# A change to a kernel

A Trainium2 kernel in raw Bass. Each change is traced through the code before it is run; then its result is given, and at the end why.

## The inputs

From the reference program:

~~~python
D_MODEL = 1024
BATCH = 1
SEQ = 512
DEPTH = 1
DEC_BATCH = 8
DEC_SEQ = 1
PAST_LEN = 2048
PAGE_SIZE = 128
HEAD_DIM = 64
D_MIX = D_MODEL
GROUP_W = D_MIX // 4
C_CONV = GROUP_W
H_NSA = GROUP_W // HEAD_DIM
H_MOBA = GROUP_W // HEAD_DIM
C_POOL = GROUP_W
CONV_W = 31
L_CMP = 32
CMP_STRIDE = 16
L_SEL = 64
N_SEL = 16
WINDOW = 512
MOBA_BLOCK = 256
MOBA_TOPK = 3
POOL_WINDOWS = (2, 4, 8, 16)
POOL_GROUPS = len(POOL_WINDOWS)
POOL_GW = C_POOL // POOL_GROUPS
POOL_MAX = max(POOL_WINDOWS)
D_FF = 4 * D_MODEL
ALPHA = (2 * DEPTH) ** 0.25
BETA = (8 * DEPTH) ** -0.25
LN_EPS = 1e-5
Q_CHUNK = 64
WIN_QBLOCK = 128
ATTN_SCALE = HEAD_DIM ** -0.5
N_CONV_IN = 2 * C_CONV
N_NSA_Q = H_NSA * HEAD_DIM
N_NSA_KV = 6 * HEAD_DIM
N_NSA_G = 3 * H_NSA
N_MOBA_IN = 3 * H_MOBA * HEAD_DIM
N_POOL_IN = C_POOL
N_IN = N_CONV_IN + N_NSA_Q + N_NSA_KV + N_NSA_G + N_MOBA_IN + N_POOL_IN
IN_SPLITS = tuple(int(s) for s in np.cumsum([N_CONV_IN, N_NSA_Q, N_NSA_KV, N_NSA_G, N_MOBA_IN]))
~~~

The reference program's inputs, by name, type and shape:

~~~text
x_prompt: float32 [1, 512, 1024]
x_sample: float32 [8, 1, 1024]
cache_moba_kv: float32 [1, 160, 128, 2, 4, 64]
cache_nsa_kv: float32 [1, 160, 128, 4, 64]
state_nsa_win: float32 [1, 8, 512, 2, 64]
state_conv: float32 [1, 8, 30, 256]
state_pool: float32 [1, 8, 15, 256]
page_table: int32 [8, 16]
w_in: float32 [1, 1024, 2188]
conv_dw: float32 [1, 31, 256]
conv_dw_b: float32 [1, 256]
conv_ln_g: float32 [1, 256]
conv_ln_b: float32 [1, 256]
conv_pw: float32 [1, 256, 256]
nsa_cmp_pos: float32 [1, 2, 32, 64]
nsa_cmp_w1: float32 [1, 2, 2048, 64]
nsa_cmp_w2: float32 [1, 2, 64, 64]
pool_w: float32 [1, 4, 64, 64]
pool_scale: float32 [1, 256]
w_out: float32 [1, 1024, 1024]
ln1_g: float32 [1, 1024]
ln1_b: float32 [1, 1024]
w_up: float32 [1, 1024, 4096]
w_down: float32 [1, 4096, 1024]
ln2_g: float32 [1, 1024]
ln2_b: float32 [1, 1024]
~~~

## The kernel

This version passes the check below. Parts that the changes do not touch are left out, as marked.

~~~python
import concourse.bass as bass
from concourse import mybir
from contextlib import ExitStack
import numpy as np
F32 = mybir.dt.float32
F32R = mybir.dt.float32r
BF16 = mybir.dt.bfloat16
I32 = mybir.dt.int32
ALU = mybir.AluOpType
ACT = mybir.ActivationFunctionType
AX = mybir.AxisListType
P = 128
D = 1024
KT = D // P
# ... lines 15 to 20 stand in the diff
NCHUNK = 128
NCMP = NCHUNK - 1
NCMP_P = T // 16 - 1
NSELB = 33
CW = 31
ALPHA = 2.0 ** 0.25
# ... lines 27 to 31 left out
S_CMP, S_Q, S_KSEL, S_KWIN, S_V, S_GATE, S_CA, S_CG, S_PO, S_MQ, S_MK, S_MV = 0, 1, 3, 4, 5, 6, 7, 9, 11, 13, 15, 17
NSLOT = 19
PANEL_SLOT = [S_CMP, S_CA, S_CA + 1, S_CG, S_CG + 1, S_Q, S_Q + 1, S_PO, S_PO + 1, S_MQ, S_MQ + 1,
              S_GATE, S_KSEL, S_V, S_MK, S_MK + 1, S_MV, S_MV + 1]
NSA_PANEL = PANEL_SLOT.index(S_Q + 1)
N_IN_PANELS = len(PANEL_SLOT)
GATE_PANEL = PANEL_SLOT.index(S_GATE)
NGATE = 12
# ... lines 40 to 42 left out
OUT0 = N_IN_PANELS
FFN = []
for _kind, _g in (("up", 0), ("up", 1), ("down", 0), ("up", 2), ("down", 1), ("up", 3), ("down", 2), ("down", 3)):
    FFN += [(_kind, _g, _n) for _n in range(KT)]
FF0 = OUT0 + KT
N_PANELS = FF0 + len(FFN)
# ... lines 49 to 53 left out
V_DW, V_DWB, V_CG, V_CB, V_PS, V_G1, V_B1, V_G2, V_B2, V_POS, V_W2, V_PW, V_PO = (
    0, 62, 64, 66, 68, 70, 78, 86, 94, 102, 134, 198, 710)
NVEC = 966
# ... lines 57 to 66 left out
    kind, t, j = COLS[n]
# ... lines 68 to 76 left out
def timeline():
    tl = [("load_x", 0), ("load_panel", 1), ("load_small", 0), ("load_panel", 2), ("load_w1", 0)]
    tl += [("split", 0)]
    tl += [("xsplit", k) for k in range(KT)]
    def panel(i, mid=()):
        out = []
        if i + 1 < N_PANELS and i + 1 != OUT0:
            out.append(("split", i + 1))
        if i + NRAW < N_PANELS and (i >= OUT0 or i + NRAW < OUT0):
            out.append(("load_panel", i + NRAW))
        out.append(("mm", i))
        out += list(mid)
        out.append(("evac", i))
        return out
# ... lines 91 to 105 left out
    M = lambda lo, hi: [s for u in range(lo, hi) for s in (("mu", u), ("mp", u - 1))]
# ... lines 107 to 109 left out
    for i in range(N_IN_PANELS):
# ... lines 111 to 144 left out
        if i == 14:
            tl += [("csc", 0), ("zcols", 0), ("win", 0), ("mu", 0)]
    tl += [("out_z", 0)]
# ... lines 148 to 152 left out
    for b in range(B + 1):
        side += [PAD] * PADS[4] + [("spv", b)] + ([("load_panel", OUT0 + b - 1)] if 1 <= b <= NRAW else [])
    side += [("split", OUT0), ("mpv", 0), ("fin", 0)]
    groups = [[("row", NR0 + n)] for n in range(NR - NR0)]
    groups[0].append(("lse", 0))
    for n in range(NC + 1):
        groups.append(([("cq", n)] if n < NC else []) + ([("lse", 1)] if n == 1 else [])
                      + ([("cv", n - 1)] if n else []) + ([("ao", out_of(n - 1))] if n and COL_LAST[n - 1] else []))
# ... lines 161 to 175 stand in the diff
        ACC.append(("mm", _s[1]))
    if _s[0] in ("pool", "cmean", "cvar"):
        ACC.append(_s)
    if _s[0] == "cpw":
# ... lines 180 to 193 stand in the diff
    return sum(reader(k) == r for k in ACC[:ACC_NO[key] + 1])
USES = [[], [], [], []]
for _s in [s for s in TL if s[0] in ("zrow", "vrow", "csc", "ctr", "cimp", "win", "mu", "mp", "stat", "back", "spv", "mpv", "fin", "lse")]:
    _k, _n = _s
    _banks = {"csc": (0,), "ctr": (1,), "cimp": (0, 1), "win": (0, 1), "back": (0, 1), "fin": (0, 1)}.get(_k, ())
# ... lines 199 to 216 left out
def build(nc, a, o):
    ctx = ExitStack()
    with ctx:
        def sem(name):
            return ctx.enter_context(nc.semaphore(name))
        at = [16512]
        def place(name, shape, dt=F32, offset=None):
            size = 4
            for s in shape[1:]:
                size *= s
            if offset is None:
                offset = at[0]
                at[0] += (size + 31) // 32 * 32
            return nc.alloc_sbuf_tensor_at(name, shape, dt, offset=offset)
        o_xres = at[0]
        xres = place("xres", [P, KT, NT])
        o_op = at[0]
        opH = place("opH", [P, KT, NT], F32R)
        opL = place("opL", [P, KT, NT], F32R)
# ... lines 236 to 239 left out
        o_z = at[0]
# ... lines 241 to 248 left out
        winV = place("winV", [P, B, 4, HD], F32, o_a + 8192)
        PT = place("PT", [P, 2, 2, T], F32, o_a + 16384)
        moba_hi = place("moba_hi", [P, 2, 4, 512], F32, o_a + 24576)
# ... lines 252 to 265 stand in the diff
        pa = place("pa", [P, T], F32, o_m + 10496)
        pb = place("pb", [P, NT], F32, o_m + 12544)
        sp = place("sp", [P, 2, B, 16], F32, o_m + 14624)
# ... lines 269 to 276 left out
        vec = place("vec", [P, NVEC])
# ... lines 278 to 290 left out
        bias = place("bias", [P, 1])
# ... lines 292 to 300 left out
        mean1024 = place("mean1024", [P, P])
# ... lines 302 to 304 left out
        epsc = onesc[:, 1:2]
# ... lines 306 to 332 left out
        psum = ctx.enter_context(nc.psum_tensor("psum", [P, 8, 512], F32))
        def acc(key):
            p = PAIR[ACC_NO[key]]
            return psum[:, 2 * p:2 * p + 2, :]
        def read(eng, key):
            eng.wait_ge(acc_read[reader(key)], nread(key))
        def bank_read(eng, k, step):
            eng.wait_ge(bfree[k], nth(k, step) + 1)
        raw_in = [sem(f"raw_in{i}") for i in range(NRAW)]
        xk_in = [sem(f"x_in{k}") for k in range(KT)]
        x_in, small_in, w1_in, ids_in = sem("x_in"), sem("small_in"), sem("w1_in"), sem("ids_in")
        nsa_in = [sem(f"nsa_in{i}") for i in range(2)]
        moba_in = [sem(f"moba_in{i}") for i in range(4)]
        win_in, selv_in, state_in = sem("win_in"), sem("selv_in"), sem("state_in")
        out_state, out_z, out_y, out_early, out_conv, out_rows = (
            sem("out_state"), sem("out_z"), sem("out_y"), sem("out_early"), sem("out_conv"), sem("out_rows"))
        xh_done, xl_done = sem("xh_done"), sem("xl_done")
        h_done, l_done, mm_done = sem("h_done"), sem("l_done"), sem("mm_done")
        acc_read = [sem("acc_read_by_scalar"), sem("acc_read_by_vector")]
        const_done = sem("const_done")
        vch, ach, pch, vtap, vln = sem("vector_chain"), sem("scalar_chain"), sem("gpsimd_chain"), sem("tap_done"), sem("ln_scaled")
        bias_in = sem("bias_in")
        xc_done, cmp_mm, cmp_t1, cmp_u, cmp_th, hid_done, kv_mm, kc_done = (
            sem("xc_done"), sem("cmp_mm"), sem("cmp_t1"), sem("cmp_u"), sem("cmp_th"), sem("hid_done"), sem("kv_mm"), sem("kc_done"))
# ... lines 357 to 387 stand in the diff
        def _(sp_):
            def load_panel(i):
                if i >= NRAW:
                    sp_.wait_ge(l_done, i - NRAW + 1)
                if OUT0 <= i < OUT0 + NRAW:
                    sp_.wait_ge(spv_mm, i - OUT0 + 1)
# ... lines 394 to 401 left out
            def load_unit(q):
                for p, v in enumerate(pages(q * 4, 4)):
                    sp_.dma_start(moba_ring[q % 4][:, p, :],
                                  a["moba_pages"][bass.ds(v, 1)].rearrange("a p n -> (a p) n")).then_inc(moba_in[q % 4], 16)
            for kind, n, *part in TL:
                if kind == "load_panel":
                    load_panel(n)
                elif kind == "load_x" and n == 0:
                    for k in range(KT):
                        sp_.dma_start(xres[:, k, :], a["xT"][:, k, :]).then_inc(xk_in[k], 16)
                        if k == 0:
                            load_panel(0)
                elif kind == "load_small":
                    sp_.dma_start(page_ids[:, :], a["page_table"]).then_inc(ids_in, 16)
                    sp_.dma_start(cst[:, :], a["consts"]).then_inc(small_in, 16)
                    sp_.dma_start(vec[:, :], a["vecs"]).then_inc(small_in, 16)
# ... lines 418 to 442 left out
                elif kind == "out_conv":
# ... lines 444 to 446 left out
                    sp_.wait_ge(pool_d, 1)
                    sp_.dma_start(o["pool_sample"], sp[:, :, :, :]).then_inc(out_conv, 16)
                elif kind == "load_lo":
                    sp_.wait_ge(conv_done, 1)
                    sp_.wait_ge(cpw_mm, 2)
                    sp_.wait_ge(pool_mm, 2)
# ... lines 453 to 455 left out
                elif kind == "out_z":
                    read(sp_, ("mm", N_IN_PANELS - 1))
                    sp_.dma_start(o["z_ksel"], zT[0:HD, S_KSEL, :]).then_inc(out_z, 16)
                    sp_.dma_start(o["z_kwin"], zT[0:HD, S_KWIN, :]).then_inc(out_z, 16)
                    sp_.dma_start(o["z_v"], zT[:, S_V, :]).then_inc(out_z, 16)
                    sp_.dma_start(o["z_moba"], zT[:, S_MK:S_MK + 4, :]).then_inc(out_z, 16)
# ... lines 462 to 465 left out
                elif kind == "mp" and n + 4 < MU:
                    sp_.wait_ge(mp_mm, n + 1)
                    load_unit(n + 4)
                elif kind == "selv" and n % 2 == 0:
                    if n == 0:
                        sp_.wait_ge(mm_done, N_IN_PANELS)
                    for p, v in enumerate(pages(4 * n, 4), 4 * n):
                        sp_.dma_start(selV[p // PAGES][:, p % PAGES, :],
                                      a["selv_pages"][bass.ds(v, 1)].rearrange("a p n -> (a p) n")).then_inc(selv_in, 16)
                elif kind == "stat" and n == 0:
                    sp_.wait_ge(mp_mm, MU - 3)
                    for p, v in enumerate(pages((B - 1) * PAGES, PAGES)):
                        sp_.dma_start(selV[B - 1][:, p, :],
                                      a["selv_pages"][bass.ds(v, 1)].rearrange("a p n -> (a p) n")).then_inc(selv_in, 16)
                elif kind == "load_x" and n == 1:
                    sp_.wait_ge(st_mm, B)
# ... lines 482 to 490 stand in the diff
            sp_.wait_ge(out_early, 32)
            sp_.wait_ge(out_conv, 48)
# ... lines 493 to 495 left out
        def _(pe):
            mm = nc.tensor.matmul
            def acc_wait(key):
                n = ACC_NO[key]
# ... lines 500 to 505 stand in the diff
            def panel(i, q=0, parts=1):
                key = ("mm", i)
                out = acc(key)
                if q == 0:
                    acc_wait(key)
                    pe.wait_ge(l_done, i + 1)
                M = P
                if i < N_IN_PANELS:
                    xh, xl = opH, opL
                    if i == GATE_PANEL:
                        M = NGATE
                elif i < FF0:
                    xh, xl = opH, opL
# ... lines 519 to 525 stand in the diff
                s = i % NW
                order = MIX_ORDER if OUT0 <= i < FF0 else range(KT)
                for t, k in list(enumerate(order))[q * KT // parts:(q + 1) * KT // parts]:
                    if i == OUT0:
                        pe.wait_ge(mixl, t + 1)
# ... lines 531 to 537 stand in the diff
                        a_h = wH[:, s].rearrange("p a b -> p (a b)")[:, k * NGATE:(k + 1) * NGATE]
# ... lines 539 to 545 stand in the diff
            def compress(rhs, n):
                for kv in range(2):
                    for r in range(8):
# ... lines 549 to 551 left out
            def cmp_kv(idx, n):
# ... lines 553 to 555 left out
                mm(psum[0:HD, 5, 0:n], vec[0:HD, V_W2:V_W2 + HD], hu[0:HD, 0, 0:n], start=True, stop=True)
                mm(psum[0:n, 5, 256:256 + HD], hu[HD:P, 0, 0:n], vec[HD:P, V_W2:V_W2 + HD], start=True, stop=True).then_inc(kv_mm, 1)
# ... lines 558 to 565 left out
            def row(n):
# ... lines 567 to 570 left out
                elif n == 0:
                    pe.wait_ge(gate_t, 1)
                    pe.wait_ge(vn_done, 1)
# ... lines 574 to 624 left out
            def pv(n):
# ... lines 626 to 633 left out
                for e in range(2):
# ... lines 635 to 637 left out
                    else:
                        src, off = {"sel": (0, 0), "win": (0, HD), "moba": (1 + t, base)}[kind]
# ... lines 640 to 649 left out
            for step in TL:
# ... lines 651 to 803 left out
                elif kind == "spv":
                    if n < B:
# ... lines 806 to 810 left out
                        nc.tensor.transpose(psum[:, 2, 0:P], Pwin[:, n, :], ident).then_inc(st_mm, 1)
# ... lines 812 to 828 left out
                    mm(out, wnew[:, 2, b, :], zs[:, 2, HD:P], start=False, stop=(b == B - 1), skip_group_check=True).then_inc(spv_mm, 1)
                elif kind == "mpv":
                    bank(1, step)
                    bank(2, step)
                    pe.wait_ge(md_done, 1)
# ... lines 834 to 844 left out
                    last.then_inc(mpv_mm, 1)
                elif kind == "fin":
                    bank(0, step)
                    bank(1, step)
                    pe.wait_ge(fin_o, 1)
                    bank_read(pe, 2, ("mpv", 0))
                    for k, src in ((0, On), (1, Om)):
# ... lines 852 to 876 stand in the diff
            steps = [0]
            def chain(ins):
                steps[0] += 1
                ins.then_inc(ach, 1)
                act.wait_ge(ach, steps[0])
            def zview(ap):
                return ap.rearrange("p (a b) -> p a b", a=2)
            up_no = 0
            for step in TL:
                kind, n, *part = step
                if kind == "xsplit":
                    act.wait_ge(xk_in[n], 16)
                    fn(opH[:, n, :], xres[:, n, :], ACT.Copy).then_inc(xh_done, 1)
                elif kind == "split":
                    act.wait_ge(raw_in[n % NRAW], 16 * (n // NRAW + 1))
                    if n >= NW:
                        act.wait_ge(mm_done, n - NW + 1)
                    if n in (OUT0, OUT0 + 1):
                        act.wait_ge(spv_mm, B - 1)
                    m = KT * (NGATE if n == GATE_PANEL else P)
                    fn(wH[:, n % NW].rearrange("p a b -> p (a b)")[:, 0:m], raw[:, n % NRAW, 0:m], ACT.Copy).then_inc(h_done, 1)
                elif kind == "evac" and n < N_IN_PANELS:
                    act.wait_ge(mm_done, n + 1)
                    slot, src = PANEL_SLOT[n], acc(("mm", n))[:, :, 0:HALF]
# ... lines 901 to 914 left out
                    last.then_inc(acc_read[0], 1)
# ... lines 916 to 1019 left out
                elif kind == "win":
                    bank_read(act, 0, step)
                    bank_read(act, 1, step)
                    fn(Pwin[:, :, :], Pwin[:, :, :], ACT.Exp).then_inc(win_exp, 1)
                elif kind == "mu":
                    u = n
                    if u < MU:
                        act.wait_ge(mmax, u + 1)
                        if u == 0:
                            act.wait_ge(out_early, 32)
                        if u >= 2:
                            act.wait_ge(mt_mm, u - 1)
                        fn(Pm[:, u % 2, :], psum[:, 0, 0:P], ACT.Exp, bias=nmM[:, u:u + 1],
                           accum_out=lM[:, u:u + 1]).then_inc(bfree[0], 1)
                elif kind == "comb" and n == 0:
                    act.wait_ge(comb_sub, 1)
                    fn(sm[:, 0:NGATE], zs[:, 0, 0:NGATE], ACT.Tanh, scale=0.5)
                    fn(eb[:, 2].rearrange("p h s -> p (h s)"), eb[:, 2].rearrange("p h s -> p (h s)"), ACT.Exp).then_inc(comb_exp, 1)
                elif kind == "back":
                    act.wait_ge(back_mm, 1)
                    fn(Wt[:, :, :], psum[:, 0, 0:13 * B].rearrange("p (s b) -> p s b", b=B), ACT.Copy).then_inc(bfree[0], 1)
                    fn(g0, psum[:, 1, 0:2], ACT.Copy).then_inc(bfree[1], 1)
                elif kind == "spv" and n < B:
                    act.wait_ge(st_mm, n + 1)
                    if n >= 2:
                        act.wait_ge(spv_mm, n - 1)
                    fn(PTw[:, n % 2, :, :], psum[:, 2, 0:P].rearrange("p (j h) -> p j h", j=4)[:, :, 0:H], ACT.Copy).then_inc(bfree[2], 1)
                elif kind == "fin":
                    act.wait_ge(fin_mm, 1)
                    for h in range(H):
                        base = HD * (h % 2)
                        last = fn(zT[base:base + HD, S_Q + h // 2, T:NT],
                                  psum[0:HD, 0, 0:256].rearrange("p (b x) -> p b x", x=32)[:, :, h], ACT.Copy)
                    last.then_inc(bfree[0], 1)
                elif kind == "msplit":
                    if n == 0:
                        act.wait_ge(mm_done, N_IN_PANELS)
                        read(act, ACC[NACC1 - 1])
                    if n == 4:
                        act.wait_ge(o_done, len(OUTS_OF))
                        bank_read(act, 0, ("fin", 0))
                        bank_read(act, 1, ("fin", 0))
                    k = MIX_ORDER[n]
# ... lines 1063 to 1093 stand in the diff
            def chain(ins):
                steps[0] += 1
                ins.then_inc(pch, 1)
                pool.wait_ge(pch, steps[0])
            for buf, value in ((mean1024[:, :], 1.0 / D), (mean256[:, :], 1.0 / 256), (onesc, 1.0), (epsc, EPS),
                               (QNa[:, :, :], 0.0), (QNb[:, :, :], 0.0), (QM[:, :, :, :], 0.0)):
                nc.gpsimd.memset(buf, value).then_inc(const_done, 1)
            up_no = 0
            for kind, n, *part in TL:
                if kind == "pdiff":
                    read(pool, ("mm", PANEL_SLOT.index(S_PO + 1)))
# ... lines 1105 to 1111 left out
                    else:
                        pool.wait_ge(pool_mm, 1)
                    def double(dst, src, w):
                        copy(dst[:, 0:w], src[:, 0:w])
                        chain(tt(dst[:, w:T], src[:, w:T], src[:, 0:T - w], ALU.add))
# ... lines 1117 to 1122 left out
                    for lo, s in ((0, pa), (HD, pb)):
                        q = slice(lo, lo + HD)
                        tt(pb[q, 0:16], s[q, 0:16], cst[q, C_INVC + 16 * n:C_INVC + 16 * n + 16], ALU.mult)
                        chain(nc.gpsimd.tensor_scalar(pb[q, 16:T], s[q, 16:T], cst[q, C_INVW + n:C_INVW + n + 1], None, ALU.mult))
                    for lo, w in ((0, w0), (HD, w1_)):
                        rows = slice(lo, lo + HD)
                        chain(copy(pb[rows, T:NT], sp[rows, n, :, 15]))
                        for k in range(1, w):
# ... lines 1131 to 1142 stand in the diff
                    up_no += 1
        @block.vector
        def _(dve):
            tt, ts, stt, red = nc.vector.tensor_tensor, nc.vector.tensor_scalar, nc.vector.scalar_tensor_tensor, nc.vector.tensor_reduce
            steps = [0]
            def chain(ins):
                steps[0] += 1
                ins.then_inc(vch, 1)
                dve.wait_ge(vch, steps[0])
            def zview(ap):
                return ap.rearrange("p (a b) -> p a b", a=2)
            def spread(ap, m):
                return ap.unsqueeze(len(ap.shape)).to_broadcast(list(ap.shape) + [m])
# ... lines 1156 to 1162 stand in the diff
                if kind == "xsplit":
                    dve.wait_ge(xh_done, n + 1)
                    tt(opL[:, n, :], xres[:, n, :], opH[:, n, :].bitcast(F32), ALU.subtract).then_inc(xl_done, 1)
                elif kind == "split":
                    dve.wait_ge(h_done, n + 1)
                    m = KT * (NGATE if n == GATE_PANEL else P)
                    tt(wL[:, n % NW].rearrange("p a b -> p (a b)")[:, 0:m], raw[:, n % NRAW, 0:m],
                       wH[:, n % NW].rearrange("p a b -> p (a b)")[:, 0:m].bitcast(F32), ALU.subtract).then_inc(l_done, 1)
                elif kind == "cmpp" or kind == "nsa":
                    idx = 0 if kind == "cmpp" else n + 1
                    m = NCMP if idx else NCMP_P
                    if idx == 0:
                        read(dve, ("mm", 0))
# ... lines 1176 to 1180 left out
                        nc.vector.tensor_copy(xc[:, :, :, 32:34], vec[:, V_POS:V_POS + 32].rearrange("p (k r h) -> p k r h", k=2, r=8)).then_inc(xc_done, 1)
# ... lines 1182 to 1188 left out
                    if kind == "nsa":
# ... lines 1190 to 1195 left out
                        tt(Psel[:, n, :].rearrange("p (s r) -> p s r", s=8), s, spread(nmS[:, n, :], HD), ALU.add).then_inc(ssel_sub, 1)
# ... lines 1197 to 1199 left out
                    stt(hu[:, 0, 0:m], hu[:, 1, 0:m], 1.0, hu[:, 2, 0:m], ALU.add, ALU.mult).then_inc(hid_done, 1)
# ... lines 1201 to 1437 left out
                elif kind == "back":
# ... lines 1439 to 1448 left out
                    last.then_inc(md_done, 1)
                elif kind == "spv" and n < B:
                    dve.wait_ge(st_mm, n + 1)
                    if n >= 2:
                        dve.wait_ge(spv_mm, n - 1)
# ... lines 1454 to 1460 left out
                elif kind == "mpv":
                    dve.wait_ge(spv_mm, B)
# ... lines 1463 to 1466 left out
                    last.then_inc(fin_o, 1)
                    dve.wait_ge(mpv_mm, 1)
                    tt(newV[:, :, :].rearrange("p c (h d) -> p c h d", h=H), psum[:, 1, :].rearrange("p (c h d) -> p c h d", c=2, h=H),
                       spread_at(spread(cst[:, C_HM:C_HM + H], HD), 1, 2), ALU.mult).then_inc(bfree[1], 1)
                    bank_read(dve, 1, step)
                    chain(red(Om[:, :, :], newV[:, :, :].rearrange("p c (h d) -> p c d h", h=H), AX.X, ALU.add))
                    tt(Om[:, :, :], Om[:, :, :], psum[:, 2, 0:P].rearrange("p (c d) -> p c d", c=2), ALU.add).then_inc(bfree[2], 1)
                elif kind == "fin":
                    dve.wait_ge(fin_mm, 1)
# ... lines 1476 to 1480 left out
                elif kind == "msplit":
                    dve.wait_ge(mixh, n + 1)
                    k = MIX_ORDER[n]
                    tt(opL[:, k, :], zT[:, MIX_SLOT[k], :], opH[:, k, :].bitcast(F32), ALU.subtract).then_inc(mixl, 1)
                elif kind == "evac" and OUT0 <= n < FF0:
                    dve.wait_ge(mm_done, n + 1)
                    dve.wait_ge(x_in, 16)
                    x = zview(xres[:, n - OUT0, :])
                    stt(x, x, ALPHA, acc(("mm", n))[:, :, 0:HALF], ALU.mult, ALU.add).then_inc(acc_read[1], 1)
# ... lines 1490 to 1527 stand in the diff
    w_in = x["w_in"][0]
    c0 = np.cumsum([0, 512, 256, 384, 12, 768, 256])
    kv, mo = c0[2], c0[4]
    r = lambda lo, n=P: list(range(lo, lo + n))
    cols = {S_CMP: r(kv), S_KSEL: r(kv + 128, 64) + r(kv + 256, 64), S_V: r(kv + 192, 64) + r(kv + 320, 64)}
    for t in range(2):
        cols[S_Q + t] = r(c0[1] + t * P)
        cols[S_CA + t] = r(c0[0] + t * P)
        cols[S_CG + t] = r(c0[0] + 256 + t * P)
        cols[S_PO + t] = r(c0[5] + t * P)
        for s, base in ((S_MQ, 0), (S_MK, 256), (S_MV, 512)):
            cols[s + t] = r(mo + base + t * P)
    def panel(w, rows, c):
        return w[rows][:, c].reshape(KT, P, len(c)).transpose(1, 0, 2)
# ... lines 1542 to 1544 left out
    for kind, g, n in FFN:
# ... lines 1546 to 1560 left out
    vec = np.zeros((P, NVEC), np.float32)
# ... lines 1562 to 1586 left out
    last = 16 * np.arange(NCMP_P) + 31
# ... lines 1588 to 1618 left out
def kernel(**inputs):
# ... lines 1620 to 1633 left out
    up = lambda v: np.ascontiguousarray(v)
# ... lines 1635 to 1643 left out
~~~

## The check

Each version is built for the chip and then run in the instruction-level simulator with its race detector on. The run must end, and the outputs must be finite and agree with the reference within bounds. A version can fail by a data race, a semaphore race, a deadlock, NaN or inf, wrong values, a read of memory that it has not written, or a refusal by the build. The simulator fills memory that was never written with NaN and refuses most reads of bytes that still belong to an earlier tile.

## Change 1, to the kernel above

~~~diff
--- before.py
+++ after.py
@@ -15,6 +15,7 @@
 T, B = 512, 8
 NT = T + B
 HALF = NT // 2
+NX = NT + 2
 H, HD = 4, 64
 PAGE, PAGES = 128, 16
 NPOOL = 160
@@ -161,15 +162,31 @@
     tl += spread(groups, side)
     tl += [("load_x", 1)]
     tl += [("msplit", q) for q in range(4, KT)]
+    def tail(n, m):
+        out = {1: [("xsum", n)]}.get(m, [])
+        out = out + [("pre", n, k) for k in {2: (3, 4), 3: (5,), 4: (6, 7)}.get(m, ())]
+        return out + [("xs", n, k) for k in {2: (0,), 3: (1, 2), 4: (3, 4), 5: (5,), 6: (6,), 7: (7,)}.get(m, ())]
     for i in range(OUT0, FF0):
-        tl += panel(i, [("mean", 0, i - OUT0 - 1)] if i > OUT0 else [])
-    tl += [("mean", 0, KT - 1), ("ln", 0)]
+        tl += panel(i, [("smean", 0)] if i == OUT0 + 2 else []) + tail(0, i - OUT0)
     for i in range(FF0, N_PANELS):
         k = i - (N_PANELS - KT)
-        tl += panel(i, [("mean", 1, k - 1)] if k > 0 else [])
-    tl += [("mean", 1, KT - 1), ("ln", 1)]
+        step = panel(i, [("smean", 1)] if k == 2 else [])
+        if i == FF0:
+            at_ = step.index(("evac", i))
+            step[at_:at_] = [("ln", 0), ("split", i + 2), ("lnv", 0)]
+        if i == FF0 + 1:
+            step.remove(("split", i + 1))
+        tl += step + (tail(1, k) if k >= 0 else [])
+        if i - FF0 < KT:
+            tl.append(("x1", i - FF0))
+        if 0 <= i - FF0 - 2 < KT:
+            tl.append(("x1a", i - FF0 - 2))
+    tl += [("ln", 1), ("lnv", 1), ("y", 0)]
     return tl
 TL = timeline()
+Y_POOL = (5, 6, 7)
+Y_POOL_SUB = (5, 6, 7, 4, 3)
+Y_ORDER = (0, 1, 5, 2, 6, 3, 4, 7)
 ACC = []
 for _s in TL:
     if _s[0] == "mm" and (len(_s) == 2 or _s[2] == 0):
@@ -180,14 +197,13 @@
         ACC += [("cpw", 0), ("cpw", 1)]
 NACC1 = ACC.index(("mm", OUT0))
 NACC0 = ACC.index(("mm", 14))
-PAIR = [1 if NACC0 <= n < NACC1 else n % 2 for n in range(len(ACC))]
+NACCF = ACC.index(("mm", FF0))
+PAIR = [1 if NACC0 <= n < NACC1 else n % 2 if n < NACCF else (0, 1, 3)[(n - NACCF) % 3] for n in range(len(ACC))]
 ACC_NO = {k: n for n, k in enumerate(ACC)}
 def reader(key):
     kind, n = key
     if kind == "mm":
-        if OUT0 <= n < FF0 or (n >= FF0 and FFN[n - FF0][0] == "down"):
-            return 1
-        return 0
+        return int(n >= OUT0)
     return {"pool": 0, "cmean": 1, "cvar": 0, "cpw": 0}[kind]
 def nread(key):
     r = reader(key)
@@ -252,14 +268,23 @@
         moba_ring = [moba_lo[:, 0], moba_lo[:, 1], moba_hi[:, 0], moba_hi[:, 1]]
         selV = [place(f"selV{b}", [P, PAGES, HD], F32, o_raw + b * PAGES * HD * 4 if b < B - 1 else o_m) for b in range(B)]
         WB = place("WB", [B, 13, P], F32, o_op + 2 * NT * 4)
-        hidH = [place(f"hidH{g}", [P, KT, NT], F32R, o_z + g * 2 * KT * NT * 4) for g in range(2)]
-        hidL = [place(f"hidL{g}", [P, KT, NT], F32R, o_z + (2 * g + 1) * KT * NT * 4) for g in range(2)]
-        o_after_hid = o_z + 4 * KT * NT * 4
+        hidH = [place(f"hidH{g}", [P, KT, NT], F32R, (o_z, o_op)[g]) for g in range(2)]
+        hidL = [place(f"hidL{g}", [P, KT, NT], F32R, (o_z, o_op)[g] + KT * NT * 4) for g in range(2)]
+        oxH = place("oxH", [P, KT, NX], F32R, o_z + 2 * KT * NT * 4)
+        oxL = place("oxL", [P, KT, NX], F32R, o_z + 2 * KT * NT * 4 + KT * NX * 4)
+        o_after_hid = o_z + 2 * KT * NT * 4 + 2 * KT * NX * 4
         relu = place("relu", [P, 2, NT], F32, o_after_hid)
         hsq = place("hsq", [P, 2, NT], F32, o_after_hid + 2 * NT * 4)
         sqb = place("sqb", [P, 2, NT], F32, o_after_hid + 4 * NT * 4)
         std = place("std", [P, NT], F32, o_after_hid + 6 * NT * 4)
         lnt = place("lnt", [P, 4, NT], F32, o_after_hid + 7 * NT * 4)
+        xsum, qsum, dmul, dmean = (lnt[:, q, :] for q in range(4))
+        def centred(eng, n, k):
+            if k < 3:
+                eng.wait_ge(ln_d, 3 * n + k + 1)
+            else:
+                read(eng, ("mm", (OUT0, N_PANELS - KT)[n] + k))
+        wcol = place("wcol", [P, 3, 2], F32, o_after_hid + 11 * NT * 4)
         zc = place("zc", [P, 2, CW - 1 + T], F32, o_m)
         sc = place("sc", [P, 2, B, CW], F32, o_m + 4352)
         yc = place("yc", [P, 2, NT], F32, o_m + 6336)
@@ -357,31 +382,30 @@
         qn_done, qm_done = sem("qn_done"), sem("qm_done")
         ssel_mm, ssel_sub, ssel_exp = sem("ssel_mm"), sem("ssel_sub"), sem("ssel_exp")
         glu_done, conv_done = sem("glu_done"), sem("conv_done")
-        zr_mm, zr_done, zc_mm, vn_done, gate_t, gate_done = sem("zr_mm"), sem("zr_done"), sem("zc_mm"), sem("vn_done"), sem("gate_t"), sem("gate_done")
+        zr_mm, zc_mm, vn_done, gate_t, gate_done = (
+            sem("zr_mm"), sem("zc_mm"), sem("vn_done"), sem("gate_t"), sem("gate_done"))
         qk_done, max_done, exp_done, sum_done, ln_done, x_done, xt_mm, xth_done, cq_done, cexp_done, pv_done, o_done, pick_done = (
             sem("qk_done"), sem("max_done"), sem("exp_done"), sem("sum_done"), sem("log_done"), sem("shift_done"), sem("shift_t"),
             sem("shift_h"), sem("cq_done"), sem("cexp_done"), sem("pv_done"), sem("o_done"), sem("pick_done"))
-        pool_d, pool_mm, pool_done = sem("pool_d"), sem("pool_mm"), sem("pool_done")
-        cm_mm, cd_done, csq_done, cv_mm, cstd, cn_done, cth, cact, cpw_mm, cpw_done = (
-            sem("cm_mm"), sem("cd_done"), sem("csq_done"), sem("cv_mm"), sem("cstd"), sem("cn_done"), sem("cth"),
-            sem("cact"), sem("cpw_mm"), sem("cpw_done"))
+        pool_d, pool_mm = sem("pool_d"), sem("pool_mm")
+        cm_mm, csq_done, cv_mm, cn_done, cth, cact, cpw_mm = (
+            sem("cm_mm"), sem("csq_done"), sem("cv_mm"), sem("cn_done"), sem("cth"), sem("cact"), sem("cpw_mm"))
         bfree = [sem(f"bank_free{k}") for k in range(4)]
-        csc_mm, csc_sub, csc_exp, csc_done, ctr_mm, ctr_done, cimp_mm, sel_done = (
-            sem("csc_mm"), sem("csc_sub"), sem("csc_exp"), sem("csc_done"), sem("ctr_mm"), sem("ctr_done"),
-            sem("cimp_mm"), sem("sel_done"))
-        win_mm, win_sub, win_exp, win_l = sem("win_mm"), sem("win_sub"), sem("win_exp"), sem("win_l")
-        ms_mm, mmax, mexp, mt_mm, mpt, mp_mm, om_done = (
-            sem("ms_mm"), sem("mmax"), sem("mexp"), sem("mt_mm"), sem("mpt"), sem("mp_mm"), sem("om_done"))
-        stat_mm, stat_done, comb_sub, comb_exp, wb_done, back_mm, back_done = (
-            sem("stat_mm"), sem("stat_done"), sem("comb_sub"), sem("comb_exp"), sem("wb_done"), sem("back_mm"),
-            sem("back_done"))
-        pscaled, st_mm, spt, spt2, spv_mm, md_done, mpv_mm, fin_o, fin_mm, fin_done = (
-            sem("pscaled"), sem("st_mm"), sem("spt"), sem("spt2"), sem("spv_mm"), sem("md_done"), sem("mpv_mm"),
-            sem("fin_o"), sem("fin_mm"), sem("fin_done"))
+        csc_mm, csc_exp, csc_done, ctr_mm, ctr_done, cimp_mm = (
+            sem("csc_mm"), sem("csc_exp"), sem("csc_done"), sem("ctr_mm"), sem("ctr_done"), sem("cimp_mm"))
+        win_mm, win_exp, win_l = sem("win_mm"), sem("win_exp"), sem("win_l")
+        ms_mm, mmax, mt_mm, mp_mm, om_done = (
+            sem("ms_mm"), sem("mmax"), sem("mt_mm"), sem("mp_mm"), sem("om_done"))
+        stat_mm, comb_sub, comb_exp, wb_done, back_mm = (
+            sem("stat_mm"), sem("comb_sub"), sem("comb_exp"), sem("wb_done"), sem("back_mm"))
+        pscaled, st_mm, spv_mm, md_done, mpv_mm, fin_o, fin_mm = (
+            sem("pscaled"), sem("st_mm"), sem("spv_mm"), sem("md_done"), sem("mpv_mm"), sem("fin_o"), sem("fin_mm"))
         mixh, mixl = sem("mixh"), sem("mixl")
-        xr_done = sem("xr_done")
         ln_mm, ln_d, ln_sq, lnv_mm, ln_std, ln_n, ln_h, ln_l = (
             sem("ln_mm"), sem("ln_d"), sem("ln_sq"), sem("lnv_mm"), sem("ln_std"), sem("ln_n"), sem("ln_h"), sem("ln_l"))
+        xsum_done, smean_mm, dsum_done, qsum_done, ln_dm, ln_dsq, ln_var, ln_r, ln_c, ln_e, ln_m, up_t, wcol_done, ln_rc, ln_pre = (
+            sem("xsum_done"), sem("smean_mm"), sem("dsum_done"), sem("qsum_done"), sem("ln_dm"), sem("ln_dsq"), sem("ln_var"), sem("ln_r"),
+            sem("ln_c"), sem("ln_e"), sem("ln_m"), sem("up_t"), sem("wcol_done"), sem("ln_rc"), sem("ln_pre"))
         relu_done, sq_done, hidh_done, hid_l_done = sem("relu_done"), sem("sq_done"), sem("hidh_done"), sem("hid_l_done")
         block = ctx.enter_context(nc.Block())
         @block.sync
@@ -482,9 +506,9 @@
                     sp_.dma_start(xres[:, :, :], a["xT"]).then_inc(x_in, 16)
                 elif kind == "ln" and n == 0:
                     sp_.dma_start(o["win_sample"][:, 0:T - 1, :], a["state_win"][:, 1:T, :]).then_inc(out_state, 16)
-                elif kind == "ln" and n == 1:
-                    for k in range(KT):
-                        sp_.wait_ge(ln_n, KT + k + 1)
+                elif kind == "y":
+                    for k in Y_ORDER:
+                        sp_.wait_ge(ln_n, KT + Y_ORDER.index(k) + 1)
                         sp_.dma_start(o["y"][:, k, :], xres[:, k, :]).then_inc(out_y, 16)
             sp_.wait_ge(out_state, 16)
             sp_.wait_ge(out_z, 16 * 4)
@@ -500,6 +524,8 @@
                 last = [m for m in range(n) if PAIR[m] == PAIR[n]]
                 if last:
                     read(pe, ACC[last[-1]])
+                if n == NACCF + 2:
+                    pe.wait_ge(ln_var, 1)
                 if n >= NACC1 and n < NACC1 + 2:
                     for k in range(4):
                         pe.wait_ge(bfree[k], len(USES[k]))
@@ -519,7 +545,7 @@
                 else:
                     kind, g, n = FFN[i - FF0]
                     if kind == "up":
-                        xh, xl = opH, opL
+                        xh, xl = oxH, oxL
                     else:
                         xh, xl = hidH[g % 2], hidL[g % 2]
                         pe.wait_ge(hid_l_done, (g + 1) * KT)
@@ -531,7 +557,7 @@
                     if i == 0:
                         pe.wait_ge(xl_done, k + 1)
                     if i == FF0:
-                        pe.wait_ge(ln_l, k + 1)
+                        pe.wait_ge(ln_l, k + 2)
                     if M == P:
                         a_h, a_l = wH[:, s, k, :], wL[:, s, k, :]
                     else:
@@ -539,7 +565,8 @@
                         a_l = wL[:, s].rearrange("p a b -> p (a b)")[:, k * NGATE:(k + 1) * NGATE]
                     for j, (w, x) in enumerate(((a_h, xh), (a_h, xl), (a_l, xh))):
                         for hf in range(2):
-                            last = mm(out[0:M, hf, 0:HALF], w, x[:, k, hf * HALF:(hf + 1) * HALF],
+                            cols = NX - HALF if hf and x.shape[2] == NX else HALF
+                            last = mm(out[0:M, hf, 0:cols], w, x[:, k, hf * HALF:hf * HALF + cols],
                                       start=(t == 0 and j == 0), stop=(t == KT - 1 and j == 2))
                 if q == parts - 1:
                     last.then_inc(mm_done, 1)
@@ -852,25 +879,31 @@
                         for c in range(2):
                             last = nc.tensor.transpose(psum[0:HD, k, c * P:(c + 1) * P], src[:, c, :], ident)
                     last.then_inc(fin_mm, 1)
-                elif kind == "mean":
-                    k = part[0]
-                    m = ("mm", (OUT0 if n == 0 else N_PANELS - KT) + k)
-                    read(pe, m)
-                    if n == 0 and k == 0:
+                elif kind == "smean":
+                    if n == 0:
                         pe.wait_ge(cexp_done, NC)
                         pe.wait_ge(o_done, len(OUTS_OF))
+                    else:
+                        pe.wait_ge(ln_c, 1)
+                    pe.wait_ge(xsum_done, n + 1)
                     for hf in range(2):
-                        last = mm(psum[:, 4 + hf, 0:HALF], mean1024[:, :], xres[:, k, hf * HALF:(hf + 1) * HALF],
-                                  start=(k == 0), stop=(k == KT - 1))
-                    if k == KT - 1:
-                        last.then_inc(ln_mm, 1)
+                        last = mm(psum[:, 4 + hf, 0:HALF], mean1024[:, :], xsum[:, hf * HALF:(hf + 1) * HALF], start=True, stop=True)
+                    last.then_inc(smean_mm, 1)
                 elif kind == "ln":
-                    for k in range(KT):
-                        pe.wait_ge(ln_sq, n * KT + k + 1)
+                    if n == 1:
+                        read(pe, ACC[max(m for m in range(len(ACC)) if PAIR[m] == 3)])
+                    for bank0, buf, last_tile, done, sig in ((4, xsum, xres[:, KT - 1, :], dsum_done, ln_mm), (6, qsum, sqb[:, (KT - 1) % 2, :], qsum_done, lnv_mm)):
+                        pe.wait_ge(done, KT - 1 + n * (KT - 2))
                         for hf in range(2):
-                            last = mm(psum[:, 6 + hf, 0:HALF], mean1024[:, :], sqb[:, k % 2, hf * HALF:(hf + 1) * HALF],
-                                      start=(k == 0), stop=(k == KT - 1))
-                        last.then_inc(lnv_mm, 1)
+                            last = mm(psum[:, bank0 + hf, 0:HALF], mean1024[:, :], buf[:, hf * HALF:(hf + 1) * HALF], start=True, stop=(n == 0))
+                        if n == 1:
+                            if bank0 == 4:
+                                centred(pe, 1, KT - 1)
+                            else:
+                                pe.wait_ge(ln_sq, 2 * KT)
+                            for hf in range(2):
+                                last = mm(psum[:, bank0 + hf, 0:HALF], mean1024[:, :], last_tile[:, hf * HALF:(hf + 1) * HALF], start=False, stop=True)
+                        last.then_inc(sig, 1)
         @block.scalar
         def _(act):
             fn = nc.scalar.activation
@@ -1063,31 +1096,47 @@
                     fn(opH[:, k, :], zT[:, MIX_SLOT[k], :], ACT.Copy).then_inc(mixh, 1)
                 elif kind == "evac" and n >= FF0 and FFN[n - FF0][0] == "up":
                     g, m = FFN[n - FF0][1:]
-                    act.wait_ge(mm_done, n + 1)
-                    if up_no >= 2:
-                        act.wait_ge(hid_l_done, up_no - 1)
-                    chain_to = nread(("mm", n))
-                    fn(zview(relu[:, up_no % 2, :]), acc(("mm", n))[:, :, 0:HALF], ACT.Relu).then_inc(acc_read[0], 1)
-                    act.wait_ge(acc_read[0], chain_to)
+                    act.wait_ge(up_t, up_no + 1)
+                    fn(relu[:, up_no % 2, :], relu[:, up_no % 2, :], ACT.Relu, bias=wcol[:, up_no % 3, 0:1], scale=-1.0).then_inc(relu_done, 1)
+                    act.wait_ge(relu_done, up_no + 1)
                     if m == 0 and g >= 2:
                         act.wait_ge(mm_done, FF0 + FFN.index(("down", g - 2, KT - 1)) + 1)
                     fn(hidH[g % 2][:, m, :], relu[:, up_no % 2, :], ACT.Square).then_inc(hidh_done, 1)
                     up_no += 1
-                elif kind == "ln":
-                    for k in range(KT):
-                        act.wait_ge(ln_d, n * KT + k + 1)
-                        if k >= 2:
-                            act.wait_ge(lnv_mm, n * KT + k - 1)
-                        fn(sqb[:, k % 2, :], xres[:, k, :], ACT.Square).then_inc(ln_sq, 1)
-                    act.wait_ge(lnv_mm, (n + 1) * KT)
-                    fn(zview(std[:, :]), psum[:, 6:8, 0:HALF], ACT.Sqrt, bias=epsc).then_inc(ln_std, 1)
-                    for k in range(KT):
-                        act.wait_ge(vln, n * KT + k + 1)
-                        b = vec[:, (V_B1, V_B2)[n] + k:(V_B1, V_B2)[n] + k + 1]
-                        if n == 0:
-                            fn(opH[:, k, :], lnt[:, k % 4, :], ACT.Identity, bias=b).then_inc(ln_h, 1)
+                elif kind == "xs":
+                    k = part[0]
+                    if k == 0 and n == 0:
+                        act.wait_ge(out_z, 16 * 4)
+                        act.wait_ge(smean_mm, 1)
+                        fn(oxH[:, :, NT], vec[:, V_B1:V_B1 + KT], ACT.Copy)
+                        fn(oxH[:, :, NT + 1], vec[:, V_G1:V_G1 + KT], ACT.Copy).then_inc(ln_h, 1)
+                    centred(act, n, k)
+                    if n == 0:
+                        fn(oxH[:, k, 0:NT], xres[:, k, :], ACT.Copy, scale=vec[:, V_G1 + k:V_G1 + k + 1]).then_inc(ln_h, 1)
+                    if k >= 2:
+                        act.wait_ge(qsum_done, n * (KT - 1) + max(k - 2, 1))
+                    fn(sqb[:, k % 2, :], xres[:, k, :], ACT.Square).then_inc(ln_sq, 1)
+                elif kind == "lnv":
+                    act.wait_ge(ln_mm, n + 1)
+                    fn(zview(dmul), psum[:, 4:6, 0:HALF], ACT.Square).then_inc(ln_dsq, 1)
+                    fn(zview(dmean), psum[:, 4:6, 0:HALF], ACT.Copy).then_inc(ln_c, 1)
+                    act.wait_ge(ln_var, n + 1)
+                    fn(std[:, :], std[:, :], ACT.Sqrt, bias=epsc).then_inc(ln_std, 1)
+                    if n == 1:
+                        act.wait_ge(ln_r, 2)
+                        fn(zview(std[:, :]), psum[:, 6:8, 0:HALF], ACT.Copy).then_inc(ln_rc, 1)
+                elif kind == "x1a":
+                    act.wait_ge(ln_m, n + 1)
+                    fn(xres[:, n, :], xres[:, n, :], ACT.Identity, bias=vec[:, V_B1 + n:V_B1 + n + 1],
+                       scale=vec[:, V_G1 + n:V_G1 + n + 1]).then_inc(ln_n, 1)
+                elif kind == "y":
+                    for q, k in enumerate(Y_ORDER):
+                        if k in Y_POOL:
+                            act.wait_ge(ln_m, KT + Y_POOL.index(k) + 1)
                         else:
-                            fn(xres[:, k, :], lnt[:, k % 4, :], ACT.Identity, bias=b).then_inc(ln_n, 1)
+                            act.wait_ge(vln, sum(z not in Y_POOL for z in Y_ORDER[:q]) + 4)
+                        fn(xres[:, k, :], xres[:, k, :], ACT.Identity, bias=vec[:, V_B2 + k:V_B2 + k + 1],
+                           scale=vec[:, V_G2 + k:V_G2 + k + 1]).then_inc(ln_n, 1)
         @block.gpsimd
         def _(pool):
             steps = [0]
@@ -1131,12 +1180,41 @@
                             chain(tt(pb[rows, T:NT], pb[rows, T:NT], sp[rows, n, :, 15 - k], ALU.add))
                     chain(nc.gpsimd.tensor_scalar(pb[:, T:NT], pb[:, T:NT], cst[:, C_INVW + n:C_INVW + n + 1], None, ALU.mult))
                     tt(pb[:, :], pb[:, :], x, ALU.subtract).then_inc(pool_d, 1)
-                if kind == "ln" and n == 0:
-                    for k in range(KT):
-                        pool.wait_ge(vln, k + 1)
-                        nc.gpsimd.tensor_scalar(xres[:, k, :], lnt[:, k % 4, :], vec[:, V_B1 + k:V_B1 + k + 1], None, ALU.add).then_inc(ln_n, 1)
+                if kind == "xsum":
+                    if n == 1:
+                        pool.wait_ge(ln_mm, 1)
+                    read(pool, ("mm", (OUT0, N_PANELS - KT)[n] + 1))
+                    nc.gpsimd.tensor_tensor(xsum, xres[:, 0, :], xres[:, 1, :], ALU.add).then_inc(xsum_done, 1)
+                elif kind == "xs" and 1 <= part[0] < KT - n:
+                    k = part[0]
+                    centred(pool, n, k)
+                    if k > 1:
+                        pool.wait_ge(dsum_done, n * (KT - 1) + k - 1)
+                    nc.gpsimd.tensor_tensor(xsum, xres[:, 0, :] if k == 1 else xsum, xres[:, k, :], ALU.add).then_inc(dsum_done, 1)
+                    pool.wait_ge(ln_sq, n * KT + k + 1)
+                    if k > 1:
+                        pool.wait_ge(qsum_done, n * (KT - 1) + k - 1)
+                    nc.gpsimd.tensor_tensor(qsum, sqb[:, 0, :] if k == 1 else qsum, sqb[:, k % 2, :], ALU.add).then_inc(qsum_done, 1)
+                elif kind == "x1":
+                    if n == 0:
+                        pool.wait_ge(ln_c, 1)
+                        pool.wait_ge(ln_r, 1)
+                        pool.wait_ge(ln_l, KT + 1)
+                        pool.wait_ge(ln_sq, KT)
+                    nc.gpsimd.tensor_tensor(xres[:, n, :], xres[:, n, :], dmean, ALU.subtract).then_inc(ln_e, 1)
+                    pool.wait_ge(ln_e, n + 1)
+                    nc.gpsimd.tensor_tensor(xres[:, n, :], xres[:, n, :], std[:, :], ALU.mult).then_inc(ln_m, 1)
+                elif kind == "y":
+                    pool.wait_ge(ln_c, 2)
+                    pool.wait_ge(ln_sq, 2 * KT)
+                    for q, k in enumerate(Y_POOL_SUB):
+                        nc.gpsimd.tensor_tensor(xres[:, k, :], xres[:, k, :], dmean, ALU.subtract).then_inc(ln_e, 1)
+                    pool.wait_ge(ln_e, KT + len(Y_POOL_SUB))
+                    pool.wait_ge(ln_rc, 1)
+                    for k in Y_POOL:
+                        nc.gpsimd.tensor_tensor(xres[:, k, :], xres[:, k, :], std[:, :], ALU.mult).then_inc(ln_m, 1)
                 elif kind == "evac" and n >= FF0 and FFN[n - FF0][0] == "up":
-                    read(pool, ("mm", n))
+                    pool.wait_ge(relu_done, up_no + 1)
                     if up_no >= 2:
                         pool.wait_ge(hid_l_done, up_no - 1)
                     nc.gpsimd.tensor_tensor(hsq[:, up_no % 2, :], relu[:, up_no % 2, :], relu[:, up_no % 2, :], ALU.mult).then_inc(sq_done, 1)
@@ -1156,7 +1234,7 @@
             def spread_at(ap, axis, m):
                 shape = list(ap.shape)
                 return ap.unsqueeze(axis).to_broadcast(shape[:axis] + [m] + shape[axis:])
-            up_no = 0
+            up_no = hid_no = 0
             taps = 0
             for step in TL:
                 kind, n, *part = step
@@ -1490,38 +1568,79 @@
                 elif kind == "evac" and n >= FF0:
                     fkind, g, m = FFN[n - FF0]
                     if fkind == "up":
-                        dve.wait_ge(sq_done, up_no + 1)
-                        dve.wait_ge(hidh_done, up_no + 1)
-                        tt(hidL[g % 2][:, m, :], hsq[:, up_no % 2, :], hidH[g % 2][:, m, :].bitcast(F32), ALU.subtract).then_inc(hid_l_done, 1)
+                        src, buf = acc(("mm", n)), relu[:, up_no % 2, :]
+                        dve.wait_ge(mm_done, n + 1)
+                        if up_no == 0:
+                            dve.wait_ge(ln_r, 1)
+                        nc.vector.tensor_copy(wcol[:, up_no % 3, :], src[:, 1, HALF:HALF + 2]).then_inc(wcol_done, 1)
+                        tt(zview(buf), src[:, :, 0:HALF], zview(std[:, :]), ALU.mult).then_inc(acc_read[1], 1)
+                        read(dve, ("mm", n))
+                        dve.wait_ge(wcol_done, up_no + 1)
+                        stt(buf, dmul, wcol[:, up_no % 3, 1:2], buf, ALU.mult, ALU.subtract).then_inc(up_t, 1)
                         up_no += 1
-                    else:
+                    if hid_no < up_no - (fkind == "up"):
+                        dve.wait_ge(sq_done, hid_no + 1)
+                        dve.wait_ge(hidh_done, hid_no + 1)
+                        hg, hm_ = [(g_, m_) for k_, g_, m_ in FFN if k_ == "up"][hid_no]
+                        tt(hidL[hg % 2][:, hm_, :], hsq[:, hid_no % 2, :], hidH[hg % 2][:, hm_, :].bitcast(F32), ALU.subtract).then_inc(hid_l_done, 1)
+                        hid_no += 1
+                    if fkind == "down":
                         dve.wait_ge(mm_done, n + 1)
                         dve.wait_ge(acc_read[1], nread(("mm", n)) - 1)
                         if g == 0 and m == 0:
                             dve.wait_ge(ln_n, KT)
                         x = zview(xres[:, m, :])
                         stt(x, x, ALPHA if g == 0 else 1.0, acc(("mm", n))[:, :, 0:HALF], ALU.mult, ALU.add).then_inc(acc_read[1], 1)
-                elif kind == "ln":
-                    G = (V_G1, V_G2)[n]
-                    dve.wait_ge(ln_mm, n + 1)
-                    read(dve, ("mm", FF0 - 1 if n == 0 else N_PANELS - 1))
-                    for k in range(KT):
-                        tt(zview(xres[:, k, :]), zview(xres[:, k, :]), psum[:, 4:6, 0:HALF], ALU.subtract).then_inc(ln_d, 1)
+                elif kind == "pre":
+                    k = part[0]
+                    dve.wait_ge(smean_mm, n + 1)
+                    if n == 0:
+                        dve.wait_ge(x_in, 16)
+                    stt(zview(xres[:, k, :]), psum[:, 4:6, 0:HALF], -4.0 / ALPHA if n == 0 else -4.0, zview(xres[:, k, :]), ALU.mult, ALU.add).then_inc(ln_pre, 1)
+                    dve.wait_ge(ln_pre, n * 5 + k - 2)
+                elif kind == "xs":
+                    k = part[0]
+                    dve.wait_ge(smean_mm, n + 1)
+                    if k < 3:
+                        read(dve, ("mm", (OUT0, N_PANELS - KT)[n] + k))
+                        stt(zview(xres[:, k, :]), psum[:, 4:6, 0:HALF], -4.0, zview(xres[:, k, :]), ALU.mult, ALU.add).then_inc(ln_d, 1)
+                    if n == 0:
+                        if k == 0:
+                            dve.wait_ge(out_z, 16 * 4)
+                            dve.wait_ge(ln_h, 1)
+                            for q, at_ in enumerate((V_B1, V_G1)):
+                                last = tt(oxL[:, :, NT + q], vec[:, at_:at_ + KT], oxH[:, :, NT + q].bitcast(F32), ALU.subtract)
+                            last.then_inc(ln_l, 1)
+                        dve.wait_ge(ln_h, k + 2)
+                        centred(dve, n, k)
+                        stt(oxL[:, k, 0:NT], xres[:, k, :], vec[:, V_G1 + k:V_G1 + k + 1], oxH[:, k, 0:NT].bitcast(F32),
+                            ALU.mult, ALU.subtract).then_inc(ln_l, 1)
+                elif kind == "lnv":
+                    dve.wait_ge(lnv_mm, n + 1)
+                    dve.wait_ge(ln_dsq, n + 1)
+                    tt(zview(std[:, :]), psum[:, 6:8, 0:HALF], zview(dmul), ALU.subtract).then_inc(ln_var, 1)
+                    if n == 1:
+                        dve.wait_ge(ln_mm, 2)
+                        dve.wait_ge(ln_sq, 2 * KT)
+                        for k in (0, 1, 2):
+                            tt(zview(xres[:, k, :]), zview(xres[:, k, :]), psum[:, 4:6, 0:HALF], ALU.subtract).then_inc(vln, 1)
                     dve.wait_ge(ln_std, n + 1)
-                    dve.wait_ge(ln_sq, (n + 1) * KT)
-                    dve.wait_ge(ln_d, (n + 1) * KT)
-                    chain(nc.vector.reciprocal(std[:, :], std[:, :]))
-                    for k in range(KT + 2):
-                        if k < KT:
-                            if k >= 4:
-                                dve.wait_ge(ln_n, n * KT + k - 3)
-                                if n == 0:
-                                    dve.wait_ge(ln_h, k - 3)
-                            stt(lnt[:, k % 4, :], xres[:, k, :], vec[:, G + k:G + k + 1], std[:, :], ALU.mult, ALU.mult).then_inc(vln, 1)
-                        if k >= 2 and n == 0:
-                            dve.wait_ge(ln_h, k - 1)
-                            dve.wait_ge(ln_n, k - 1)
-                            tt(opL[:, k - 2, :], xres[:, k - 2, :], opH[:, k - 2, :].bitcast(F32), ALU.subtract).then_inc(ln_l, 1)
+                    if n == 0:
+                        chain(nc.vector.reciprocal(std[:, :], std[:, :]))
+                        dve.wait_ge(ln_c, 1)
+                        tt(dmul, dmean, std[:, :], ALU.mult).then_inc(ln_r, 1)
+                        dve.wait_ge(ln_r, 1)
+                    else:
+                        nc.vector.reciprocal(psum[:, 6:8, 0:HALF], zview(std[:, :])).then_inc(ln_r, 1)
+                        dve.wait_ge(ln_r, 2)
+                elif kind == "y":
+                    for k in Y_ORDER:
+                        if k not in Y_POOL:
+                            if k in Y_POOL_SUB:
+                                dve.wait_ge(ln_e, KT + Y_POOL_SUB.index(k) + 1)
+                            else:
+                                dve.wait_ge(vln, 3)
+                            tt(zview(xres[:, k, :]), zview(xres[:, k, :]), psum[:, 6:8, 0:HALF], ALU.mult).then_inc(vln, 1)
 def layouts(x):
     f = lambda v: np.ascontiguousarray(v)
     xT = np.concatenate([x["x_prompt"].reshape(T, D), x["x_sample"].reshape(B, D)], 0).T
~~~

### Trace

1. Hunks in order.
 - `NX = 522`.
 - The timeline gains `xsum`, `smean`, `pre`, `xs`, `x1`, `x1a`, `lnv` and `y`, and moves `split` FF0+2 earlier.
 - `PAIR` rotates 0, 1, 3 for the FFN, and `reader` is 1 from OUT0.
 - `hidH/L[1]` move onto opH/opL. `oxH/oxL` are new, lnt is split into xsum, qsum, dmul and dmean, and `wcol` is added.
 - The semaphore list is changed.
 - SP gets `y`. PE gets a `ln_var` wait, 262-column halves, `smean` and a new `ln`.
 - ACT, Pool and DVE get new evacuation and LN code.

2. Timeline. In panel FF0 the list becomes split FF0+1, load_panel FF0+NRAW, mm FF0, ln, split FF0+2, lnv, evac FF0. The later `step.remove(("split", i + 1))` takes away the duplicate, so `l_done` still counts panels in ascending order. Every `xs` k appears once per n: 0 at m=2, 1 and 2 at m=3, 3 and 4 at m=4, then 5, 6, 7. `pre` covers 3..7 before their final evacuations.

3. Placement. hid 0 takes 33280 bytes from o_z. oxH and oxL take 16704 each, so `o_after_hid` moves from 66560 to 66688, and wcol adds 24. What lies beyond that is in left-out lines. oxH starts at zT slot 16 (33280/2080), the MK/MV slots. ACT waits `out_z` 64 and `smean_mm` 1 before writing, and PE reaches smean after `o_done` and after msplit's readers. hidH[1] overwrites opH. Its first write follows `up_t` 9, hence the mm of up(1,0), which PE completes after all OUT panels.

4. PSUM pairs. mm FF0 uses pair 0, FF0+1 pair 1, FF0+2 pair 3 (banks 6, 7). The n=0 variance sum sits in banks 6, 7, and `pe.wait_ge(ln_var, 1)` holds FF0+2 until DVE has read it. Could that deadlock? PE issues ln before FF0+1 and DVE meets lnv before evac FF0, so no. For n=1 the last pair-3 entry is offset 61 of 64 (63 is pair 0), and `read(pe, ...)` covers it. Banks 4, 5 belong to no accumulator here, and smean 1 waits `ln_c` 1, which follows ACT's reads.

5. Mean shift at n=0. xsum = x0+x1 after acc_read of OUT0+1. DVE applies -4·mean to k<3 after evacuation, and -4/ALPHA·mean to k≥3 before `x*ALPHA + psum`. Both give the same shift c. `ln_pre` waits are 1..5, then 6..10. ln_d is 3 per n. `centred` uses ln_d for k<3 and acc_read otherwise. Pool's rewrite of xsum at k=1 waits ln_d 2, which implies smean has finished reading.

6. Sums. n=0: dsum and qsum reach 7, and PE waits KT-1 = 7. n=1: k=1..6 gives 13, and PE waits 7+6 = 13, then adds xres[7] and sqb[1] directly after acc_read and `ln_sq` 16. sqb reuse: k=2 and 3 wait qsum 1, k=4 waits 2, k=7 at n=1 waits 12. At n=1, k=0 and 1 have no wait, but ACT earlier waited `ln_var` 1, which lies behind qsum 7 and the PE read. Closed.

7. Extra columns. `NX - HALF` = 262, so hf=1 takes columns 260:522 of ox and writes bank columns 0:262, below 512. Columns 520, 521 hold b and g in high and low form: ACT's two copies then ln_h 1, and DVE's two subtractions then ln_l 1. mm FF0 waits `ln_l` k+2, reaching 9 for k=7. No unwritten column is read.

8. Up evacuation. wcol[0]=W·b, wcol[1]=W·g. DVE forms buf = S·r, then dmul·Wg − buf with dmul = δ·r. ACT applies Relu(−buf + Wb), which equals W(g(x−δ)r+b). The algebra holds. Same-engine reads after writes are closed by `read(dve, ...)` and the wcol_done wait.

9. Lagged hidL. up 0: none; up 1: hid 0; up 2 overwrites relu slot 0 after hid 0 waited sq_done 1 and hidh_done 1. After up 15, hid_no is 15; the first down evacuation does the sixteenth. Down 0 needs 8, which is present. Down 1 needs 16, produced during down 0. Down 2 needs 24, produced at down 1's first evacuation. Down 3 needs 32, produced at down 2's. No cycle. wcol with three slots is freed earlier than relu with two.

10. Residual. Pool x1 waits ln_c, ln_r, ln_l 9 and ln_sq 8 before altering xres. ACT x1a waits ln_m. Down 0 waits ln_n 8, last produced after FF0+9, before FF0+16. Operands of Pool are all SBUF, as the Trainium skill's PSUM page demands.

11. Final y. vln is 3 from lnv, then one for each of 0, 1, 2, 3, 4. ACT waits 4 for k=0, 5 for k=1, 8 for k=4. Pool's subtractions give ln_e 9..13; DVE waits 12 for k=4 and 13 for k=3. Pool products for 5, 6, 7 give ln_m 9..11, matching ACT. SP waits ln_n 9..16. Pool's write to xres[7] follows `ln_c` 2, hence ln_mm 2, hence PE's read. std: reciprocal reads it, ln_r 2, then ACT rewrites it, and Pool waits ln_rc.

12. Bank sharing. After ln_r 2, ACT copies banks 6, 7 to std while DVE's y products read banks 6, 7 without waiting `ln_rc`. Likewise DVE's k=0..2 subtractions read banks 4, 5 while ACT's dmean copy may still read them, because only ln_dsq is awaited. The Trainium skill's PSUM page says two readers on one bank also collide on silicon. Is this a data race for the check? Both sides only read, so no value depends on order. In printed spv code ACT reads bank 2 after st_mm while DVE waits on the same count, which suggests shared reads, although DVE's lines are left out. This stays the open risk.

13. Removed semaphores (`zr_done`, `cstd` and others) appear in no printed use; any use in left-out lines cannot be judged.

14. Weighing: counts, buffers and algebra close. The riskiest new access is the ACT copy of banks 6:8 beside DVE's reads. The write before both is ordered by `ln_r` 2, leaving only a read against a read. A bank conflict is the main alternative; the forecast is that the version passes.

Verdict before the run: it passes the check (chance of passing: 69 in 100).

### Result

The version failed with a data race.

~~~text
PsumBankConflict: PSUM bank conflict (core 0): DVE READ(psum) and the earlier Activation READ(psum) both use PSUM bank 4, partitions 0-31, and nothing orders them: the earlier instruction is Activation instruction #509 and engine DVE is only synchronized with Activation instructions through #508.
Prior Instruction I-10572 : ACT Activation out=[dt.float32@lnt_82_set+1560:[[2080, 128], [1, 520]]] in=[dt.float32@psum_set+2048:[[4096, 128], [512, 2], [1, 260]], 0, 1, 0] func=ActivationFunctionType.Copy  update:S[ln_c]++1
Current Instruction I-12566 : DVE TensorTensor wait:S[ln_sq]>=16 out=[dt.float32@xres_49_set:[[4160, 128], [1, 520]]] in=[dt.float32@xres_49_set:[[4160, 128], [1, 520]], dt.float32@psum_set+2048:[[4096, 128], [512, 2], [1, 260]]] op=AluOpType.subtract  update:S[ln_scaled]++1
~~~

## Trying a fix

Step 12 found it. Activation #509, I-10572, is the `dmean` copy that increments `ln_c`; #508 is the square behind `ln_dsq`. DVE's I-12566 needs `ln_c` 2. Step 12's sibling, `y` products beside the `std` copy of banks 6 and 7, needs `ln_rc` 1.

~~~diff
--- before.py
+++ after.py
@@ -1622,4 +1622,5 @@
                     if n == 1:
                         dve.wait_ge(ln_mm, 2)
+                        dve.wait_ge(ln_c, 2)
                         dve.wait_ge(ln_sq, 2 * KT)
                         for k in (0, 1, 2):
@@ -1634,4 +1635,5 @@
                         nc.vector.reciprocal(psum[:, 6:8, 0:HALF], zview(std[:, :])).then_inc(ln_r, 1)
                         dve.wait_ge(ln_r, 2)
+                        dve.wait_ge(ln_rc, 1)
                 elif kind == "y":
                     for k in Y_ORDER:
~~~

`ln_c` 2 puts the `dmean` copy before DVE's subtractions in banks 4 and 5; `ln_rc` 1 puts the `std` copy before the products in banks 6 and 7. Neither wait can deadlock: ACT needs only `ln_mm` 2 for the first, and DVE has already issued the reciprocal for the second. Buffers and counts stay unchanged. The remaining risk is a later fault or wrong values in the final stage, which the run had not yet finished. Chance of passing: 88 in 100.

The patched version passed the check.

The run confirms that the two waits clear the conflict and that nothing it hid shows; the patched version was not run on a chip. The patch cures the fault and gives up only ACT's copies overlapping DVE's reads. `dve.wait_ge(ln_mm, 2)` is redundant, since ACT waits for `ln_mm` ahead of `ln_c`. The `ln_rc` hunk was not tested alone, so the run does not prove that the check needs it, though the printed code shows that pair unordered too.

## Why change 1 failed

Rule: ScalarE and VectorE accesses to one PSUM bank and quadrant need an order, read against read included. The message enforces it, and the Trainium skill's PSUM page states it.

Before the change the two engines stayed apart in the LN code: DVE subtracted the mean from banks 4 and 5, while ACT took only the variance, from banks 6 and 7. The change made ACT read the mean banks too, and later banks 6 and 7 beside DVE's products.

A chip would be exposed too: the page measured ScalarE-read with VectorE-read raising `PSUM_COLLISION`, with wrong data for the readers. This kernel was not run on one.

The trace in hindsight. Step 12 found the exact pair and cited the page on colliding readers, then discounted it because "no value depends on order". That test does not suit PSUM banks. The page counts reads against reads, so step 12 already held the answer. The support it took from `spv` rested on a DVE read that is not printed.

Step 12's other pair, in banks 6 and 7, is likewise unordered in the printed code. The failing run did not report it; the patched version orders it as well.

Step 4 has a false number: pair 3 needs an offset of remainder 2 by 3, so its last entry is offset 62, not 61. The `max(...)` expression selects it anyway. Step 14 repeated the dismissal.

To carry over. When ScalarE and VectorE both read the same quadrant of a PSUM bank, check that the engine that goes second waits for the other's last read there, not just for an earlier read or the matmul that filled the bank. Read against read counts as a conflict.
